# A change to a kernel

A Trainium2 kernel in Tile. Each change is traced through the code before it is run; then its result is given, and at the end why.

## The inputs

From the reference program:

~~~python
D_MODEL = 1024
BATCH = 1
SEQ = 512
DEPTH = 1
DEC_BATCH = 1
DEC_SEQ = 64
PAST_LEN = 256
CHUNK = 64
Q_BLOCK = 128
EPS = 1e-6
SSD_HEADS = 8
SSD_HEAD_DIM = 64
SSD_WIDTH = SSD_HEADS * SSD_HEAD_DIM
SSD_GROUPS = 2
D_STATE = 128
CONV_W = 4
CONV_DIM = SSD_WIDTH + 2 * SSD_GROUPS * D_STATE
MLA_HEADS = 8
QK_NOPE = 64
QK_ROPE = 32
V_HEAD = 64
Q_LORA = 256
KV_LORA = 128
MLA_WIDTH = MLA_HEADS * V_HEAD
ROPE_BASE = 10000.0
MIX_WIDTH = SSD_WIDTH + MLA_WIDTH
S_Z = SSD_WIDTH
S_XBC = S_Z + CONV_DIM
S_DT = S_XBC + SSD_HEADS
S_Q = S_DT + Q_LORA
IN_PROJ = S_Q + KV_LORA + QK_ROPE
D_FF = -(-(8 * D_MODEL) // (3 * 256)) * 256
kernel_name = "hybrid_ssd_mla_streaming_step"
~~~

The reference program's inputs, by name, type and shape:

~~~text
x_prompt: float32 [1, 512, 1024]
x_sample: float32 [1, 64, 1024]
cache_mla_ckv: float32 [1, 1, 256, 128]
cache_mla_krope: float32 [1, 1, 256, 32]
state_ssm: float32 [1, 1, 8, 64, 128]
state_conv: float32 [1, 1, 3, 1024]
w_in: float32 [1, 1024, 1960]
w_uq: float32 [1, 256, 768]
w_uk: float32 [1, 128, 8, 64]
w_uv: float32 [1, 128, 8, 64]
w_out: float32 [1, 1024, 1024]
norm_mix: float32 [1, 1024]
q_norm: float32 [1, 256]
kv_norm: float32 [1, 128]
ssd_norm: float32 [1, 512]
conv_w: float32 [1, 4, 1024]
conv_b: float32 [1, 1024]
dt_bias: float32 [1, 8]
a_log: float32 [1, 8]
d_skip: float32 [1, 8]
norm_ffn: float32 [1, 1024]
w_gate: float32 [1, 1024, 2816]
w_up: float32 [1, 1024, 2816]
w_down: float32 [1, 2816, 1024]
norm_final: float32 [1024]
~~~

## The kernel

This version passes the check below. Parts that the changes do not touch are left out, as marked.

~~~python
from contextlib import ExitStack
import numpy as np
import concourse.bacc as bacc
import concourse.bass as bass
import concourse.tile as tile
from concourse import mybir
from concourse.bass_utils import run_bass_kernel_spmd
from concourse._compat import with_exitstack
F32 = mybir.dt.float32
F32R = mybir.dt.float32r
AF = mybir.ActivationFunctionType
ALU = mybir.AluOpType
AX = mybir.AxisListType.X
PSUM = bass.MemoryType.PSUM
DRAM = bass.MemoryType.DRAM
P = 128
D = 1024
KT = D // P
TP, TS = 512, 64
T = TP + TS
TH = T // 2
PAST = 256
NKEY = T + PAST
H = 8
LQ, LKV = 256, 128
NOPE, ROPE, HD = 64, 32, 64
DFF = 2816
FT = DFF // P
FH = FT // 2
EPS = 1e-6
SCALE = (NOPE + ROPE) ** -0.5
UPW = 3 + TP + 3 + TS
LAST = 18
C_NM, C_NF, C_NL, C_QN, C_KN, C_SN = 0, 8, 16, 24, 26, 27
C_CW, C_CB, C_DS, C_DB, C_AL, C_N = 31, 63, 71, 75, 83, 91
WT_XBC, WT_Z = 0, 8
SM_M = 48
ORDER_CONV = "c3 c6 D c0 c2 U K R c4 c1 c5 c7 Q"
ORDER_SSD = "z0 a4 e4 b4 a0 z2 z1 s4 e0 a1 e1 z3 b0 P g4 s0 a2 g0 b1 s1 v0 v1 e2 a3 e3 g1 p0 b2 q00 k00 k01 q01 p1 k11 s2 b3 s3 g3 g2 k10 q10"
ORDER_ATT = "q11 N S03 y0 y1 y2 S01 S02 S00 S04 S13 y3 T00 X t0 S12 S11 T02 T01 F0 S14 p2 q20 V0 k20 k21 q21 S23 S10 W0 p3 T11 S24 S22 q30 F2 T12 T10 S21 k30 q31 k31 F3 S20 t1 V1 W1 S33 S32 T20 S30 t2 T21 T22 S34 V2 W2 T32 S31 F4 F5 F7 T31 T30 t3 F6 W3 V3"
ORDER_FFN = "O0 O1 Q0 G0 O2 x0 O3 Q1 Q3 O5 x1 Q2 O4 Q4 O6 x2 O7 Q5 x3 Q7 Q6"
@with_exitstack
def hybrid_layer_kernel(ctx: ExitStack, tc: tile.TileContext, a, o):
    nc = tc.nc
    pe, act, dve, pool, sp = nc.tensor, nc.scalar, nc.vector, nc.gpsimd, nc.sync
    def open_pool(name, **kw):
        p = tc.tile_pool(name=name, reuse_waits="tile", **kw)
        return p, p.__enter__()
    def close(p):
        p.__exit__(None, None, None)
    cst = ctx.enter_context(tc.tile_pool(name="cst", bufs=1))
    tpool = ctx.enter_context(tc.tile_pool(name="tpool", bufs=7))
    wpool = ctx.enter_context(tc.tile_pool(name="wpool", bufs=7))
    midp = ctx.enter_context(tc.tile_pool(name="midp", bufs=1))
    cpool = ctx.enter_context(tc.tile_pool(name="cpool", bufs=5))
    a_, apool = open_pool("apool", bufs=4)
    y_, ypool = open_pool("ypool", bufs=4, side="right")
    dpool = ctx.enter_context(tc.tile_pool(name="dpool", bufs=1, space=DRAM))
    psA_, psA = open_pool("psA", bufs=2, space=PSUM)
    def slot(pl, tag, name, **kw):
        return pl.tile([P, 2, T], F32, tag=tag, name=name, **kw)
    def tmp(name, w=T):
        return tpool.tile([P, UPW], F32, tag="t", name=name)[:, :w]
    def halves(ap):
        return ap.rearrange("p (a b) -> p a b", a=2)
    par = cst.tile([P, C_N], F32, name="par")
    act.dma_start(par, a["par"])
    act.preload_act_table_set("natural_log_exp_and_others")
    ident = cst.tile([P, P], F32, name="ident")
    upper = cst.tile([P, P], F32, name="upper")
    ones = cst.tile([P, P], F32, name="ones")
    pool.memset(ones, 1.0)
    epsb = cst.tile([P, 1], F32, name="epsb")
    pool.memset(epsb, EPS)
    nepsb = cst.tile([P, 1], F32, name="nepsb")
    pool.memset(nepsb, -0.5 * EPS)
    def col(c):
        return par[:, c : c + 1]
    wout = [wpool]
    def wslot(wp, name, dt=F32):
        return wp.tile([P, 1024], dt, tag="w", name=name)
    def split_weights(raw, name, wp=None):
        n = raw.shape[1]
        hi, lo = (wslot(wp or wout[0], f"{z}_{name}", F32R)[:, :n] for z in ("wh", "wl"))
        act.copy(hi, raw)
        dve.tensor_tensor(lo, raw, hi.bitcast(F32), ALU.subtract)
        return hi, lo
    def weights(src, n, name):
        raw = wslot(wpool, f"wr_{name}")
        sp.dma_start(raw[:, :n], src)
        return split_weights(raw[:, :n], name)
    def product(ps, terms, n, start=True, stop=True, m=P):
        last = len(terms) - 1
        for k, ((whi, wlo), (xhi, xlo)) in enumerate(terms):
            for i, (w, x) in enumerate(((whi, xhi), (whi, xlo), (wlo, xhi))):
                for hf in range(2):
                    pe.matmul(
                        ps[:m, hf, :n], w, x[:, hf * n : (hf + 1) * n],
                        start=start and k == 0 and i == 0, stop=stop and k == last and i == 2,
                    )
    def wk(w, k, m=P):
        return tuple(z[:, k * m : (k + 1) * m] for z in w)
    def hilo(s):
        r = s.bitcast(F32R)
        return r[:, 0], r[:, 1]
    def split_scaled(s, src, g):
        act.activation(s.bitcast(F32R)[:, 0], src, AF.Copy if g is None else AF.Identity, scale=1.0 if g is None else g)
        if g is None:
            dve.tensor_tensor(s.bitcast(F32R)[:, 1], src, s[:, 0], ALU.subtract)
        else:
            dve.scalar_tensor_tensor(s.bitcast(F32R)[:, 1], src, g, s[:, 0], ALU.mult, ALU.subtract)
    def sum_squares(ssq, src, first):
        if first:
            act.activation(ssq, src, AF.Square)
        else:
            q = tmp("sq", src.shape[1])
            act.activation(q, src, AF.Square)
            dve.tensor_tensor(ssq, ssq, q, ALU.add)
    def mm_tile(name):
        return psA.tile([P, 2, 512], F32, tag="mm", name=name)
    def channel_sums(ssq, ps):
        for hf in range(2):
            pe.matmul(ps[:, hf, :TH], ones, ssq[:, hf * TH : (hf + 1) * TH], start=True, stop=True)
        return ps
    def norm_steps(R, src, n, view=lambda z: z, eps=True):
        w = R.shape[1] if len(R.shape) == 2 else T
        y0, nv, u = (view(tmp(f"nr_{z}", w)) for z in "yvu")
        def first():
            act.activation(y0, src, AF.Ln, scale=1.0 / n, bias=epsb if eps else 0.0)
            dve.tensor_scalar(nv, src, -0.5 / n, -0.5 * EPS if eps else 0.0, ALU.mult, ALU.add)
            act.activation(y0, y0, AF.Exp, scale=-0.5)
            act.activation(u, y0, AF.Square)
        def second():
            dve.tensor_tensor(u, u, nv, ALU.mult)
            dve.scalar_tensor_tensor(R, u, 1.5, y0, ALU.add, ALU.mult)
        return first, second, nv
    def norm_half(R, src, n, view=lambda z: z):
        first, second, nv = norm_steps(R, src, n, view)
        first()
        second()
        return nv
    def norm_factor(R, ps, n):
        norm_half(halves(R), ps[:, :, :TH], n, halves)
    NF = 3
# ... lines 145 to 148 left out
    R1 = cst.tile([P, T], F32, name="R1")
    R1h = halves(R1)
    pss = [psS.tile([P, 2, 512], F32, name=f"ps_first{i}") for i in range(2)] + [mm_tile("ps_first2")]
# ... lines 152 to 154 left out
    xsd, bc, sz = (midp.tile([P, 4, T], F32, tag=z, name=z) for z in ("xsd", "bc", "sz"))
    xrs = []
    for k in range(KT):
# ... lines 158 to 160 left out
        wr = st.tile([P, NF * P], F32, tag="raw", name=f"wr_first{k}", bufs=KT)
        wh = st.tile([P, NF * P], F32R, tag="hi", name=f"wh_first{k}")
        wl = st.tile([P, NF * P], F32R, tag="lo", name=f"wl_first{k}")
# ... lines 164 to 177 left out
    ckv = ckp.tile([P, 2, NKEY], F32R, name="ckv")
    krall = ckp.tile([ROPE, NKEY], F32, name="krall")
    qk_, qkp = open_pool("qkp", bufs=1, side="right")
    qk_bufs = [
        (qkp.tile([100, 2, T], F32, name=f"qs{i}"), qkp.tile([100, 2, NKEY], F32, name=f"ks{i}")) for i in range(2)
# ... lines 183 to 186 left out
        for sign in (1, -1):
# ... lines 188 to 208 left out
    def small_ps(tag, name):
        return psb.tile([P, 512], F32, tag=tag, name=name)
    def norm_ps():
        return psb.tile([P, 2, 512], F32, tag="nm", name="ps_norm", bufs=1)
    def steps(order, **do):
        for z in order.split():
            do[z[0]](*(int(i) for i in z[1:]))
    def in_tile(t, m=P):
        w = weights(a["w_in"][t][:, : KT * m], KT * m, f"in{t}")
        ps = mm_tile(f"ps_in{t}")
        product(ps, [(wk(w, k, m), xs[k]) for k in range(KT)], TH, m=m)
        return ps[:m, :, :TH]
    k1, k2, kr1, kr2, kt, qt0, qt1 = (
        rotp.tile([P, T], F32, name=z) for z in ("k1", "k2", "kr1", "kr2", "kt", "qt0", "qt1")
    )
    wsm = rotp.tile([P, KT, SM_M], F32, name="w_small")
# ... lines 225 to 228 left out
        for hf in range(2):
# ... lines 230 to 233 left out
    for hf in range(2):
        cols = slice(hf * TH, (hf + 1) * TH)
# ... lines 236 to 256 left out
    NCH = 5
    NC8 = NCH * H
    g1 = lambda name, w=NC8: ckp.tile([P, w], F32, name=name)
    ch = lambda z: z.rearrange("p (c h) -> p c h", h=H)
    dt, e, s1, qq, acc = g1("dt"), g1("sp_e"), g1("sp_s"), g1("sp_q"), g1("sp_a")
    ea, dA, cum, ncum = g1("ea", H), g1("dA"), g1("cum"), g1("ncum")
    cumT = ckp.tile([NC8, P], F32, name="cumT")
    cumD = dpool.tile([NC8, P], F32, name="cumD")
    def step_sizes():
        pdt = small_ps("sc", "ps_dt")
# ... lines 267 to 289 left out
    def step_sums():
        pcum = small_ps("sc", "ps_cum")
        pe.matmul(pcum[:, :NC8], upper, dA, start=True, stop=True)
        dve.tensor_copy(cum, pcum[:, :NC8])
        dve.tensor_scalar(ncum, pcum[:, :NC8], -1.0, None, ALU.mult)
    def step_rows():
        pct = small_ps("sc", "ps_cumT")
        pe.transpose(pct[:NC8, :P], cum, ident)
        dve.tensor_copy(cumT, pct[:NC8, :P])
        pool.dma_start(cumD, cumT)
    hcw = cst.tile([P, 40], F32, name="hcw")
    dve.tensor_scalar(hcw, par[:, C_CW : C_CW + 40], 0.5, None, ALU.mult)
    hist = cst.tile([P, 8, 3], F32, name="hist")
    sp.dma_start(hist, a["state_convT"])
    nconv = cst.tile([P, 8, 6], F32, name="nconv")
    def conv_tile(t):
        ps = in_tile(WT_XBC + t)
        up = tmp(f"up{t}", UPW)
# ... lines 308 to 315 left out
        acc = tmp(f"cacc{t}", n)
# ... lines 317 to 319 left out
        th = tmp(f"cth{t}", n)
# ... lines 321 to 324 left out
    def k_rope():
        kr = (kr1, kr2)
        c16, s16 = cs[0:16, 0], cs[0:16, 1]
        for i, (f, g, op) in enumerate(((c16, s16, ALU.subtract), (s16, c16, ALU.add))):
            dve.tensor_tensor(kr[i][0:16], k1[0:16], f, ALU.mult)
            dve.tensor_tensor(kt[0:16], k2[0:16], g, ALU.mult)
            dve.tensor_tensor(kr[i][0:16], kr[i][0:16], kt[0:16], op)
            pool.dma_start(krall[i * 16 : i * 16 + 16, :T], kr[i][0:16])
        pool.dma_start(krall[:, T:], a["cache_kropeT"])
        pool.dma_start(o["kropeT"], krall[:, :T])
# ... lines 335 to 355 left out
    def bank(tag, name):
        return (psq if tag == "sc" else psh).tile([P, 512], F32, tag=tag, name=name, bufs={"sc": 3, "pp": 3, "hm": 2}[tag])
    def product_halves(terms, n, name, evac, hfs=(0, 1)):
        for hf in hfs:
            ps = bank("hm", f"{name}_{hf}")
            cols = slice(hf * n, (hf + 1) * n)
            for k, ((whi, wlo), (xhi, xlo)) in enumerate(terms):
                for i, (w, x) in enumerate(((whi, xhi), (whi, xlo), (wlo, xhi))):
                    pe.matmul(
                        ps[:, :n], w, x[:, cols], start=k == 0 and i == 0, stop=k == len(terms) - 1 and i == 2,
                    )
            evac(ps[:, :n], cols)
    def z_tile(t):
        w = weights(a["w_in"][WT_Z + t], 1024, f"z{t}")
        zh, th = tmp(f"zh{t}"), tmp(f"zt{t}")
        def evac(ps, cols):
            dve.scalar_tensor_tensor(zh[:, cols], ps, 0.5, R1[:, cols], ALU.mult, ALU.mult)
        product_halves([(wk(w, k), xs[k]) for k in range(KT)], TH, f"ps_z{t}", evac)
        act.activation(th, zh, AF.Tanh)
        dve.scalar_tensor_tensor(sz[:, t], th, 1.0, zh, ALU.add, ALU.mult)
    ssd_, sd = open_pool("ssd", bufs=2, side="right")
    hs = sd.tile([P, 512], F32, tag="hT", name="h_s0", bufs=3)
# ... lines 378 to 380 left out
    def chunk_a(c):
        L = P if c < 4 else TS
        t0 = c * P
        tk = slice(t0, t0 + L)
        cb = sd.tile([P, H, P], F32, tag="cumb", name=f"cumb{c}")
        sp.dma_start(cb, cumD[c * H : c * H + H].unsqueeze(0).to_broadcast([P, H, P]))
        el = sd.tile([P, H], F32, tag="el", name=f"el{c}")
        act.activation(el, cb[:, :, L - 1], AF.Exp)
        ecp = sd.tile([P, 4, P], F32, tag="ecp", name=f"ecp{c}")
# ... lines 390 to 395 left out
        xdt = sd.tile([P, 512], F32, tag="xdt", name=f"xdt{c}")
# ... lines 397 to 404 left out
        bt = sd.tile([P, 256], F32, tag="bt", name=f"bt{c}")
        act.copy(bt[:L], pb[:L, :256])
        half[c] = L, tk, cb, ecp, el, xdt, pb, bt
    def chunk_e(c):
        L, tk, cb, ecp, el, xdt, pb, bt = half.pop(c)
# ... lines 410 to 413 left out
        E = sd.tile([P, H, P], F32, tag="E", name=f"E{c}")
# ... lines 415 to 417 left out
        xw = sd.tile([P, 512], F32, tag="xw", name=f"xw{c}")
# ... lines 419 to 429 left out
        L, tk, ecp, el, xdt, bt, xw, wts = pre[c]
        yv = xsd[:, :, tk]
        py = bank("pp", f"ps_y{c}")
# ... lines 433 to 449 left out
    def chunk_s(c):
        L, tk, ecp, el, xdt, bt, xw, wts = pre.pop(c)
# ... lines 452 to 455 left out
        hn = sd.tile([P, 512], F32, tag="hT", name=f"h_{c}", bufs=3)
# ... lines 457 to 468 left out
    def gate(c):
        L = P if c < 4 else TS
        tk = slice(c * P, c * P + L)
        yv = xsd[:, :, tk]
        dve.tensor_tensor(yv, yv, sz[:, :, tk], ALU.mult)
        q = tmp(f"ysq{c}", 4 * L).rearrange("p (t l) -> p t l", t=4)
        act.activation(q, yv, AF.Square)
        ps = bank("pp", f"ps_g{c}")[:, :L]
        for t in range(4):
            pe.matmul(ps, ones, q[:, t], start=t == 0, stop=t == 3)
        act.copy(ssy[:, tk], ps)
    KTILES = [(i * P, P) for i in range(4)] + [(TP, TS), (T, P), (T + P, P)]
# ... lines 481 to 497 left out
        qs, ks = qk_bufs[p % 2]
# ... lines 499 to 504 left out
        def evac_q(ps, cols):
            for j in range(2):
                (dve.tensor_copy if j else act.copy)(qs[0:64, j, cols], ps[64 * j : 64 * j + 64])
        def evac_k(ps, cols):
            for j in range(2):
                act.copy(ks[0:64, j, cols], ps[64 * j : 64 * j + 64])
# ... lines 511 to 515 left out
    def table():
        tc.keep_in_program_order(act.preload_act_table_set("natural_log_exp_and_others"))
# ... lines 518 to 523 left out
    def soft(p, i, scs, nk):
        n = len(scs)
        mx = ap_.tile([P, 2], F32, tag="mx", name="mx", bufs=4)
        sm = ap_.tile([P, 2], F32, tag="sm", name="sm", bufs=4)
        pr = ap_.tile([P, n, nk], F32, tag=f"pr{i}", name=f"pr_{p}_{i}", bufs=2)
# ... lines 529 to 539 left out
        qs, ks = qks[p]
# ... lines 541 to 554 left out
    SBLOCKS = ((0, 0, TS), (1, TS, P), (2, TS + P, P))
    def turn(p, b0):
        bs = ((0,), (1,), (2, 3))[b0]
        w = sum(4 - b for b in bs) * P
        pt = ap_.tile([P, 2, w], F32, tag=f"pt{bs[0]}", name=f"pt{p}_{bs[0]}")
        for j in range(2):
            pp, k = bank("pp", f"ptp{p}_{bs[0]}_{j}"), 0
            for b in bs:
                pts[p, b, j] = pt[:, j, k : k + (4 - b) * P]
                for i in range(b, 4):
                    pe.transpose(pp[:, k : k + P], prs[p, i][:, j, b * P : b * P + P], ident)
                    k += P
            (dve.tensor_copy if j else act.copy)(pt[:, j], pp[:, :w])
    def turn_s(p):
        pt = ap_.tile([P, 3 * P], F32, tag="pts", name=f"pts{p}")
        pp = bank("pp", f"ptp{p}_s")
        for b, k0, kn in SBLOCKS:
            pe.transpose(pp[:kn, b * P : b * P + P], prs[p, 4][:, 0, k0 : k0 + kn], ident)
        act.copy(pt[:TS, :P], pp[:TS, :P])
        dve.tensor_copy(pt[:, P : 3 * P], pp[:, P : 3 * P])
        pts[p, 4] = pt
    def cat(p, pv, q):
        if p not in ocs:
            ocs[p] = slot(cpool, "c", f"cat_o{p}")
        o = ocs[p]
        act.copy(o.bitcast(F32R)[:, 0, q], pv)
        dve.tensor_tensor(o.bitcast(F32R)[:, 1, q], pv, o[:, 0, q], ALU.subtract)
    def values(p):
        pv = bank("pp", f"pv{p}")
        for b in range(4):
            for j in range(2):
                h = 2 * p + j
                pe.matmul(
                    pv[64 * j : 64 * j + 64, b * P :], V[b][:, h * HD : (h + 1) * HD], pts[p, b, j],
                    start=b == 0, stop=True, skip_group_check=b > 0,
                )
        cat(p, pv, slice(0, TP))
    def values_s(p):
        pv = bank("pp", f"pvs{p}")[:, :TS]
        for b, k0, kn in SBLOCKS:
            for j in range(2):
                h = 2 * p + j
                pe.matmul(
                    pv[64 * j : 64 * j + 64], V[4 + b][:kn, h * HD : (h + 1) * HD],
                    pts[p, 4][:kn, b * P + j * TS : b * P + j * TS + TS], start=b == 0, stop=b == 2,
                )
        cat(p, pv, slice(TP, T))
    w_o, begun = {}, set()
    def out_tile(hfs, t):
        terms = []
        for hf in hfs:
            if (hf, t // 2) not in w_o:
                w_o[hf, t // 2] = weights(a["w_out"][hf, t // 2], 1024, f"out{hf}_{t}")
            w = tuple(z[:, t % 2 * 512 : t % 2 * 512 + 512] for z in w_o[hf, t // 2])
            x = cat_y if hf == 0 else [hilo(ocs[k]) for k in range(4)]
            terms += [(wk(w, k), x[k]) for k in range(4)]
        begun.add(t)
        def evac(ps, cols):
            dve.tensor_tensor(x2[t][:, cols], ps, x2[t][:, cols], ALU.add)
        product_halves(terms, TH, f"ps_o{hfs[-1]}_{t}", evac)
    cat_y, x2, x2t = [], [], []
    Ry = tmp("Ry")
    def norm_y():
        for hf in range(2):
            cols = slice(hf * TH, (hf + 1) * TH)
            norm_half(Ry[:, cols], ssy[:, cols], 512)
    def cat_tile(t):
        dve.scalar_tensor_tensor(xsd[:, t], xsd[:, t], col(C_SN + t), Ry, ALU.mult, ALU.mult)
        s = slot(ypool, "a1", f"cat_y{t}")
        split_scaled(s, xsd[:, t], None)
        cat_y.append(hilo(s))
    def load_x2():
        for i2, tag in enumerate(("bc", "sz")):
            z = midp.tile([P, 4, T], F32, tag=tag, name=f"x2_{i2}")
            sp.dma_start(z, a["xT"][:, 4 * i2 : 4 * i2 + 4])
            x2t.append(z)
            x2.extend(z[:, j] for j in range(4))
    ocs = {}
    steps(
        ORDER_ATT, g=gate, N=norm_y, y=cat_tile, X=load_x2, S=scores, T=turn, t=turn_s, V=values, W=values_s,
        F=lambda t: out_tile((0,), t), **pairs,
# ... lines 636 to 640 left out
    w2pool = ctx.enter_context(tc.tile_pool(name="w2pool", bufs=11, reuse_waits="tile"))
    xop = ctx.enter_context(tc.tile_pool(name="xop", bufs=1, reuse_waits="tile"))
    fz = midp.tile([P, 4, T], F32, tag="xsd", name="fz")
# ... lines 644 to 647 left out
    def x_operands(kp):
        last = len(xops) == 3
        if last:
            close(y_)
            pl = ctx.enter_context(tc.tile_pool(name="xop_last", bufs=1, reuse_waits="tile"))
        z = (pl if last else xop).tile([P, 2, 7, TH], F32, name=f"xop{kp}")
# ... lines 654 to 666 left out
    def gu_weights(f):
        r1, r2, s1, s2 = (wslot((w2pool, wpool)[f > 0], f"gu{f}_{z}") for z in range(4))
        sp.dma_start(r2, a["w_gu"][f, :, 1])
        gu_dma.append(sp.dma_start(r1, a["w_gu"][f, :, 0]).ins)
        l, r = (lambda z: z[:, :512]), (lambda z: z[:, 512:])
        dve.tensor_tensor(l(s1), l(r2), r(r2), ALU.add)
        dve.tensor_tensor(l(s2), l(r2), l(r1), ALU.subtract)
        dve.tensor_tensor(r(s1), l(s1), l(r1), ALU.subtract)
        dve.tensor_tensor(r(s2), r(r1), r(s1), ALU.subtract)
        a22 = wslot(w2pool, f"gu{f}_a22", F32R)
        act.copy(l(a22), r(r2))
        out = {"A22": (l(a22), r(a22))}
        for names, w in (("A11", "A12"), r1), (("S1", "S2"), s1), (("S3", "S4"), s2):
            w = split_weights(w, f"gu{f}_{names[0]}", wp=w2pool)
            for i, n in enumerate(names):
                out[n] = tuple(z[:, 512 * i : 512 * i + 512] for z in w)
        dve.tensor_tensor(r(a22), r(r2), l(a22).bitcast(F32), ALU.subtract)
        return out
    w_gu, squared, gu_dma = {}, [], []
    def square(t):
        sum_squares(ss2, x2[t], not squared)
        squared.append(t)
    def prefetch(f):
        w_gu[f] = gu_weights(f)
    def last_out(t):
        hfs = (1,) if t in begun else (0, 1)
        if t == 6:
            with tc.issue_after(gu_dma[0]):
                out_tile(hfs, t)
        else:
            out_tile(hfs, t)
    steps(ORDER_FFN, G=prefetch, O=last_out, Q=square, x=x_operands)
    KPS = tuple(int(z[1]) for z in ORDER_FFN.split() if z[0] == "x")
    PRODUCTS = (("A11", XB11), ("A12", XB21), ("S4", XB22), ("A22", XT4), ("S1", XT1), ("S2", XT2), ("S3", XT3))
    def block_product(ps, w, i, kps=KPS, first=True, last=True, onto=False):
        n, xi = PRODUCTS[i - 1]
        for kp in kps:
            (whi, wlo), x = wk(w[n], kp), xops[kp][:, :, xi]
            for j, (p, q) in enumerate(((whi, x[:, 0]), (whi, x[:, 1]), (wlo, x[:, 0]))):
                pe.matmul(
                    ps, p, q, start=not onto and first and kp == kps[0] and j == 0,
                    stop=onto or (last and kp == kps[-1] and j == 2), skip_group_check=onto,
                )
    def fbank(tag, name):
        return bank(tag, name)[:, :TH]
    prod, Ri = {}, fz[:, 2]
    HC = [slice(hf * TH, (hf + 1) * TH) for hf in range(2)]
    def combine(i, ps, g, u):
        gl, gr, ul, ur = g[:, :TH], g[:, TH:], u[:, :TH], u[:, TH:]
        if i == 1:
            act.copy(gl, ps)
            return
        for out, other in {6: ((ul, gl),), 2: ((gl, gl),), 5: ((ur, ul),), 3: ((gr, ur),), 7: ((ur, ur), (ul, ul)), 4: ((ul, ul),)}[i]:
            dve.tensor_tensor(out, other, ps, ALU.add)
    ORDER = (1, 6, 2, 5, 3, 7, 4)
    def gu_first():
        f, w = 0, w_gu.pop(0)
        g, u = tmp(f"g{f}"), tmp(f"u{f}")
        b = [fbank(tag, f"ps_p0_{i}") for tag, i in zip(("sc", "pp", "sc", "pp", "sc", "pp", "hm"), ORDER)]
        for n, kp in enumerate(KPS[:3]):
            for ps, i in zip(b, ORDER):
                block_product(ps, w, i, [kp], n == 0, False)
        for ps, i in zip(b, ORDER):
            block_product(ps, w, i, KPS[3:], False)
            combine(i, ps, g, u)
        for hf in range(2):
            ps = fbank("hm", "ps_n2")
            pe.matmul(ps, ones, ss2[:, hf * TH : (hf + 1) * TH], start=True, stop=True)
            cols = HC[hf]
            nv = norm_half(R2[:, cols], ps, D)
            act.mul(ss3[:, cols], nv, -2.0 * D * EPS / P)
            dve.scalar_tensor_tensor(Ri[:, cols], nv, -2.0, R2[:, cols], ALU.mult, ALU.mult)
        dve.tensor_tensor(g, g, R2, ALU.mult)
        finish(f, g, u)
    def finish(f, g, u):
        act.activation(g, g, AF.Silu)
        dve.tensor_tensor(u, u, g, ALU.mult)
        s = slot(cpool, "c", f"pr{f}")
        split_scaled(s, u, None)
        prod[f] = hilo(s)
    def gu_steps(f):
        w = w_gu.pop(f) if f in w_gu else gu_weights(f)
        g, u = tmp(f"g{f}"), tmp(f"u{f}")
        gl, gr, ul, ur = g[:, :TH], g[:, TH:], u[:, :TH], u[:, TH:]
        x, y, z = fbank("sc", f"ps_x{f}"), fbank("pp", f"ps_y{f}"), fbank("pp", f"ps_z{f}")
        def m1():
            block_product(x, w, 1)
            act.copy(gl, x)
        def m6():
            block_product(x, w, 6, onto=True)
            act.copy(ul, x)
        def m7():
            block_product(z, w, 7)
            act.copy(ur, z)
        def m2():
            block_product(y, w, 2)
            dve.tensor_tensor(gl, y, gl, ALU.add)
            dve.tensor_tensor(gl, gl, R2[:, :TH], ALU.mult)
        def m5():
            block_product(x, w, 5, onto=True)
            dve.tensor_tensor(ur, x, ur, ALU.add)
        def m4():
            block_product(z, w, 4, onto=True)
            dve.tensor_tensor(ul, z, ul, ALU.add)
        def m3():
            block_product(x, w, 3, onto=True)
            dve.tensor_tensor(gr, x, R2[:, TH:], ALU.mult)
            finish(f, g, u)
        return m1, (m4, m3), (m6, m7, m2, m5)
    wout[0] = w2pool
    def down_terms(fs, t):
        w = weights(a["w_down"][t][:, fs[0] * P : (fs[-1] + 1) * P], len(fs) * P, f"d{fs[0]}_{t}")
        return [(wk(w, k), prod[f]) for k, f in enumerate(fs)]
    def down_half(ps, terms, cols, first=True, last=True):
        for k, ((whi, wlo), (xhi, xlo)) in enumerate(terms):
            for i, (w, x) in enumerate(((whi, xhi), (whi, xlo), (wlo, xhi))):
                pe.matmul(
                    ps, w, x[:, cols], start=first and k == 0 and i == 0, stop=last and k == len(terms) - 1 and i == 2,
                )
    def down(fs):
        for t in range(KT):
            terms = down_terms(fs, t)
            dn = tmp(f"dn{fs[0]}_{t}")
            for hf, cols in enumerate(HC):
                ps = fbank(("hm", "sc", "pp")[(2 * t + hf) % 3], f"ps_d{fs[0]}_{t}")
                down_half(ps, terms, cols)
                if fs[0] == 0:
                    dve.tensor_tensor(x2[t][:, cols], x2[t][:, cols], Ri[:, cols], ALU.mult)
                act.copy(dn[:, cols], ps)
            pool.dma_start(x2[t], dn, accum_op=ALU.add)
    CUTS = (0, 5, 10, 14, LAST, FT)
    PARTS = tuple(range(i, j) for i, j in zip(CUTS, CUTS[1:]))
    gu_first()
    late = ()
    for part in PARTS:
        for f in part:
            if f:
                first, rest, middle = gu_steps(f)
                for step in (first, *late, *middle):
                    step()
                late = rest
            if f == part[0] and f:
                for step in late:
                    step()
                late = ()
                down(prev)
        prev = part
    for step in late:
        step()
    tc.keep_in_program_order(act.preload_act_table_set("natural_log_exp_and_others"))
    NL = len(prev)
    wd = [weights(a["w_dlast"][i], 1024, f"dl{i}") for i in range(NL)]
    def last_terms(t):
        return [(wk(wd[(t * NL + k) // KT], (t * NL + k) % KT), prod[f]) for k, f in enumerate(prev)]
    R3 = R1
    sql = tmp("sq_last")
    parts = [slice(0, 320), slice(320, T)]
    def lbank(tag, name, i):
        return bank(tag, name)[:, : parts[i].stop - parts[i].start]
    def add(t, i, ps):
        y = x2[t][:, parts[i]]
        dve.tensor_tensor(y, ps, y, ALU.add)
    def gain(t, i):
        y = x2[t][:, parts[i]]
        act.activation(y, y, AF.Identity, scale=col(C_NL + t))
    def outs(i, t, r, rp):
        y = x2[t][:, parts[i]]
        if t == KT - 1:
            dve.scalar_tensor_tensor(y, y, col(C_NL + t), r, ALU.mult, ALU.mult)
        elif t in POOLS[i]:
            pool.tensor_tensor(y, y, rp, ALU.mult)
        else:
            dve.tensor_tensor(y, y, r, ALU.mult)
    SENDS = ((2, sp), (3, act), (4, sp), (5, act), (0, sp), (6, act), (7, sp), (1, act))
    def send(i, t, n, q):
        q.dma_start(o["yT"][:, t : t + n, parts[i]], x2t[t // 4][:, t % 4 : t % 4 + n, parts[i]])
    POOLS = ((), (0, 1))
    ORDERS = ((0, 4, 1, 5, 2, 3, 6, 7), (0, 2, 3, 1, 4, 5, 6, 7))
    OUTS = {3: (0, 1), 4: (2, 3), 5: (4,), 6: (5,), 7: (6, 7)}
    ps = [lbank(tag, f"ps_l0_{t}", 0) for t, tag in enumerate(("hm", "hm", "sc", "pp"))]
    for t in range(4):
        down_half(ps[t], last_terms(t)[:-1], parts[0], True, False)
    for t in range(KT):
        if t < 4:
            p = ps[t]
            down_half(p, last_terms(t)[-1:], parts[0], False, True)
        else:
            p = lbank(("hm", "sc", "pp")[t % 3], f"ps_l0_{t}", 0)
            down_half(p, last_terms(t), parts[0])
        add(t, 0, p)
        z = sql[:, parts[0]] if t == 1 else tmp("sq", parts[0].stop)
        act.activation(z, x2[t][:, parts[0]], AF.Square)
        if t < KT - 1:
            gain(t, 0)
        if t in (0, 2, 4):
            pool.tensor_tensor(ss3[:, parts[0]], ss3[:, parts[0]], z, ALU.add)
        elif t == KT - 1:
            for z in (sql[:, parts[0]], z):
# ... lines 865 to 868 left out
    BL = [slice(b, b + P) for b in range(0, W1, P)]
    def token_sums(ps, x, start, stop):
        for b, cols in enumerate(BL):
            pe.matmul(ps[:, b : b + 1], x[:, cols], ones[:, :1], start=start and b == 0, stop=stop and b == len(BL) - 1, skip_group_check=True)
    def done(i, r, rp):
        for k, t in enumerate(ORDERS[i]):
            yield lambda: outs(i, t, r, rp)
    with tc.manual_schedule(engines={pe.engine, dve.engine, pool.engine, act.engine}):
        pn0, pn1 = lbank("sc", "ps_n3_0", 0), bank("pp", "ps_n3_1")[:, : len(BL)]
        first, second, _ = norm_steps(pn0, pn0, D, eps=False)
        q = []
        sent = [set(), set()]
        def out(i, k, r, rp):
            t = ORDERS[i][k]
            outs(i, t, r, rp)
            sent[i].add(t)
            if i == 0 and t ^ 1 in sent[i]:
                send(i, t & 6, 2, sp)
# ... lines 887 to 907 left out
        first, second, _ = norm_steps(Rt, pn1, D, eps=False)
# ... lines 909 to 911 left out
        for _ in range(5):
            pe.matmul(warm[:, :P], ones, ones, start=True, stop=True)
        pr1 = [lbank("sc", f"ps_r3_{z}", 1) for z in range(2)]
        for b, cols in enumerate(BL):
            if b:
                act.mul(diag[:, cols], ident, Rt[:, b : b + 1])
            else:
                dve.tensor_scalar(diag[:, cols], ident, Rt[:, b : b + 1], None, ALU.mult)
        for z in pr1:
            for cols in BL:
                pe.matmul(z[:, cols], ones, diag[:, cols], start=True, stop=True)
        act.copy(R3[:, parts[1]], pr1[1])
        for k in range(KT):
            out(1, k, pr1[0], R3[:, parts[1]])
        for t, q in SENDS:
            send(1, t, 1, q)
    close(psH_)
    close(psQ_)
    issue_in_order(tc, nc)
def _places(text):
    for z in text.split():
        a, _, b = z.partition("-")
        yield from range(int(a), int(b or a) + 1)
def issue_in_order(tc, nc):
    engines = {"PE": nc.tensor, "DVE": nc.vector, "ACT": nc.scalar, "POOL": nc.gpsimd, "SP": nc.sync}
    info = mybir.DependencyInfo(mybir.DependencyClass.NoSync, mybir.DependencyReason.DATA)
    for name, text in ISSUE.items():
        made = [i for i in nc.cur_bb.bb.instructions if i.engine == engines[name].engine]
        order = list(_places(text))
        for a, b in zip(order, order[1:]):
            tc.add_manual_dep(made[b], made[a].name, info, reason="issue order")
ISSUE = {
# ... lines 944 to 957 left out
1342-1343 1348-1355 1344-1347 1322-1341 1356-1511 1572 1512-1559 1575-1576 1560-1571 1577 1596-1598 1578 1573-1574
1593 1584-1585 1579 1581-1583 1602-1604 1623-1625 1594-1595 1614 1586 1605-1606 1590-1592 1611-1613 1632-1634
1587-1589 1608-1610 1607 1580 1599-1601 1620-1622 1641 1626-1628 1647-1648 1629-1631 1649 1642-1643 1615-1616
1635-1637 1617-1619 1638-1640 1653 1656 1658-1667 1644-1646 1650-1652 1654-1655 1668-1669 1657 1682 1694-1705
1683-1693 1670-1681 1730-1741 1706-1729 1742-1748 1754-1766 1749-1751 1778-1789 1767-1777 1752-1753 1790-1824 1850
1825 1862-1873 1838-1847 1851-1852 1886-1887 1853-1861 1826-1828 1848-1849 1829-1831 1898-1902 1832-1837 1874-1885
1888-1892 1903-1909 1893-1897 1910-1939 1946-1957 1940-1945 1958-1993 2018 2030-2041 1994-2005 2093-2094 2019-2029
2006-2017 2095-2099 2054-2065 2042-2053 2078-2090 2066-2068 2091-2092 2100-2107 2069-2076 2123 2077 2108-2122 2124
""",
    "DVE": """
1 0 2-3 48 4-5 7 6 9 12 8 10-11 13-15 17 16 18-20 23 21-22 49 24 58 25 30 26 85 27-29 31-34 67-68 106 36 69 108 37 105
# ... lines 969 to 978 left out
356 353 361 368 377 354 370-371 369 372 375-376 373-374 382 390 378 384 383 385-386 379 389 387 380 397 388 381 393
405 395 391 396 398 394 392 400 399 401 403 402 420 406 404 408 407 409 412 410 417 414 411 413 418 462 416 421 423
419 464 425 422 424 415 433 431 426 432 429 428 427 438 430 434 469 463 436 435 437 439 442 441 443 466 440 444 451
465 446 467-468 452-453 445 447 455 454 448 473 475 456 477 476 474 457 472 470 478 458 449 479 488 459 490 485 492
480 489 491 471 450 503 481 505 493-494 482 460 495 487 500 507 504 496 506 518 461 508 502 510 556 509 512 483 525
511 497 520 519 501 522 486 484 559 521 515 513 517 544 523-524 498 530 537-538 527 541 516 526 499 540 528 514 529
532 547 543 546 549 533 552 539 534 561 550 531 553 563 562 564 535
""",
    "ACT": """
0-5 8 6-7 10 9 13 11 14 12 15 17-18 16 21 19 24 20 23 40 22 25 44 26-27 51 28-33 48-49 55 34-35 37 36 59 50 41-42
# ... lines 989 to 993 left out
208 203 216 233 217 197 204-205 210 213 225 219 232 220 239 206 222 241 223 221 240 228 242-243 224 270 234 229 227
230 237 236 271 231 244 235 247 238 245 248-251 246 256 254 260 253 261 255 258 262 257 264 252 266 265 263 267-268
277 269 259 272-276 283 279-281 284 286 282 278 292 285 290 287 289 288 301 291 293 295 294 297 299 296 300 302-303
298 308 304-305 309 306 311 328 307 310 315-316 312-314 329 317 330 318-319 331 335 320-324 332 336 334 333 325 337
339 338 344-345 342 346 343 326 347-348 353-355 352 351 327 356-357 362 340 363 360 358 341 361 364-366 349 373 376
350 359 379 370 367 369 368 382 385 388 371 391 394
""",
    "POOL": """
0-3 7 18 28 4 8 5 9 6 10 26 11 27 12 29 13-17 20-23 19 24-25 31 30 32-42 53 55 57 59 54 56 58 60 43-52 61-68 101-105
""",
    "SP": """
11-14 16 15 17-20 23 22 25 21 24 31 26 32 39-40 36 33 38 41-42 37 43-47 55 77 62 79 54 56 58 63 81 57 60 59 61 68 66
# ... lines 1006 to 1008 left out
def _tables():
    inv = (1.0 / (10000.0 ** (np.arange(0, ROPE, 2, dtype=np.float32) / np.float32(ROPE)))).astype(np.float32)
    pos = np.concatenate([np.arange(TP), PAST + np.arange(TS)]).astype(np.float32)
    ang = (pos[None, :] * inv[:, None]).astype(np.float32)
    cs = np.stack([np.cos(ang), np.sin(ang)], axis=1).astype(np.float32)
    return np.tile(cs, (H, 1, 1))
def _layout(v):
    c = np.ascontiguousarray
    f = lambda n: np.asarray(v[n])
    ins = {}
    x = np.concatenate([f("x_prompt")[0], f("x_sample")[0]], axis=0)
# ... lines 1020 to 1022 left out
    def tile_k(cols):
        m = cols.shape[1]
        r = np.zeros((P, KT * P), cols.dtype)
        r[:, : KT * m] = cols.reshape(KT, P, m).transpose(1, 0, 2).reshape(P, KT * m)
        return r
    sm = np.zeros((D, SM_M), w.dtype)
    sm[:, 0:16] = w[:, k0 + LKV : k0 + LKV + 16]
    sm[:, 32:48] = w[:, k0 + LKV + 16 : k0 + LKV + 32]
    sm[:, 16:24] = w[:, d0 : d0 + H]
    first = [w[:, k0 : k0 + LKV]] + [w[:, q0 + P * i : q0 + P * i + P] for i in range(2)]
    ins["w_first"] = c(np.concatenate(first, axis=1).reshape(KT, P, 3 * P).transpose(1, 0, 2))
    ins["w_small"] = c(sm.reshape(KT, P, SM_M).transpose(1, 0, 2))
    blocks = [w[:, x0 + P * i : x0 + P * i + P] for i in range(8)]
    blocks += [w[:, z0 + P * i : z0 + P * i + P] for i in range(4)]
    ins["w_in"] = np.stack([tile_k(b) for b in blocks])
    wq = f("w_uq")[0].reshape(2, P, H, NOPE + ROPE)
    wuk = f("w_uk")[0].reshape(LKV, H * NOPE)
# ... lines 1040 to 1047 left out
    ins["w_out"] = c(f("w_out")[0].reshape(2, 4, P, 4, 2, P).transpose(0, 3, 2, 4, 1, 5).reshape(2, 4, P, 1024))
    g = f("w_gate")[0].reshape(KT, P, FT, P).transpose(2, 1, 0, 3)
    u = f("w_up")[0].reshape(KT, P, FT, P).transpose(2, 1, 0, 3)
    eo = lambda z: np.concatenate([z[:, :, 0::2].reshape(FT, P, 512), z[:, :, 1::2].reshape(FT, P, 512)], axis=2)
# ... lines 1052 to 1060 left out
    ins["par"] = c(np.concatenate([
# ... lines 1062 to 1065 left out
        np.tile(f("dt_bias")[0], (P, 1)), np.tile(f("a_log")[0], (P, 1)),
# ... lines 1067 to 1071 left out
_OUTS = {
    "yT": (P, KT, T), "ckvT": (LKV, T), "kropeT": (ROPE, T), "ssm_pT": (P, 512), "ssm_sT": (P, 512), "convT": (P, 8, 6),
}
def kernel(**inputs):
    ins = _layout(inputs)
    nc = bacc.Bacc("TRN2", target_bir_lowering=False, num_devices=1)
    a = {n: nc.dram_tensor(f"in_{n}", z.shape, mybir.dt.from_np(z.dtype), kind="ExternalInput").ap() for n, z in ins.items()}
    o = {n: nc.dram_tensor(f"out_{n}", s, F32, kind="ExternalOutput").ap() for n, s in _OUTS.items()}
# ... lines 1080 to 1092 left out
~~~

## The check

Each version is built for the chip and then run in the instruction-level simulator with its race detector on. The run must end, and the outputs must be finite and agree with the reference within bounds. A version can fail by a data race, a semaphore race, a deadlock, NaN or inf, wrong values, a read of memory that it has not written, or a refusal by the build. The simulator fills memory that was never written with NaN and refuses most reads of bytes that still belong to an earlier tile. Tile gives a tile its slot at its first write; tiles of one tag take their slots in the order in which the code first writes them, while other ready work may be reordered; a deadlock over slots is found when the kernel is built. The race detector takes semaphore waits and drains, with what follows from them, as order. Queue order serves between TensorE's matmuls and transposes, except in the row-tile case below; on another engine it does not order a compute instruction's write after an earlier compute instruction's read, whatever the distance. It also counts as data races, when nothing orders them, two engines on one PSUM bank and 32-partition quadrant, reads included; two matmuls from different row tiles of one tiling mode into one bank and quadrant; and two Pool instructions in which different Q7 cores both read or both write the same 16 partitions, the cores being counted from each operand's start partition. A wait on an engine's compute instruction covers its earlier compute instructions. Most reads of SBUF or PSUM bytes last written under another tensor's name are refused, padding included.

## Change 1, to the kernel above

~~~diff
--- before.py
+++ after.py
@@ -740,10 +740,41 @@
         finish(f, g, u)
     def finish(f, g, u):
         act.activation(g, g, AF.Silu)
+        if f in PAIRED:
+            finish_pair(f, g, u)
+            return
         dve.tensor_tensor(u, u, g, ALU.mult)
         s = slot(cpool, "c", f"pr{f}")
         split_scaled(s, u, None)
         prod[f] = hilo(s)
+    raw_pair, pair_ops, pair_tiles = {}, {}, []
+    def finish_pair(f, g, u):
+        k, second = f // 2, f % 2
+        if not second:
+            raw_pair[k] = slot(cpool, "c", f"up{k}")
+        b = raw_pair[k]
+        dve.tensor_tensor(b[:, second], u, g, ALU.mult)
+        if not second:
+            return
+        if len(pair_tiles) < 2:
+            pair_tiles.append(midp.tile([P, 4, T], F32, tag=("bc", "sz")[len(pair_tiles)], name=f"pair{k}"))
+        z = pair_tiles[(k - 1) % 2].rearrange("p a b -> p (a b)").bitcast(F32R)
+        b = b.rearrange("p a (h n) -> p (a h) n", h=2)
+        d13, d4 = tmp(f"d13_{k}").rearrange("p (a n) -> p a n", a=2), tmp(f"d4_{k}", TH).unsqueeze(1)
+        dve.tensor_tensor(d13, b[:, 0:2], b[:, 1:4:2], ALU.subtract)
+        dve.tensor_tensor(b[:, 1], d13[:, 1], b[:, 0], ALU.subtract)
+        dve.tensor_tensor(d4[:, 0], b[:, 1], b[:, 2], ALU.add)
+        bh, bl = (slot(cpool, "c", f"{n}{k}").bitcast(F32R).rearrange("p a (h n) -> p (a h) n", h=2) for n in ("uph", "upl"))
+        th, tl = (z[:, 3 * TH * i : 3 * TH * i + 3 * TH].rearrange("p (a n) -> p a n", a=3) for i in range(2))
+        ops = {}
+        for raw, hi, lo, names in (
+            (b, bh, bl, ("B11", "T2", "B21", "B22")), (d13, th[:, 0:2], tl[:, 0:2], ("T1", "T3")), (d4, th[:, 2:], tl[:, 2:], ("T4",)),
+        ):
+            act.copy(hi, raw)
+            dve.tensor_tensor(lo, raw, hi.bitcast(F32), ALU.subtract)
+            for i, n in enumerate(names):
+                ops[n] = hi[:, i], lo[:, i]
+        pair_ops[k] = ops
     def gu_steps(f):
         w = w_gu.pop(f) if f in w_gu else gu_weights(f)
         g, u = tmp(f"g{f}"), tmp(f"u{f}")
@@ -774,28 +805,106 @@
             finish(f, g, u)
         return m1, (m4, m3), (m6, m7, m2, m5)
     wout[0] = w2pool
-    def down_terms(fs, t):
-        w = weights(a["w_down"][t][:, fs[0] * P : (fs[-1] + 1) * P], len(fs) * P, f"d{fs[0]}_{t}")
-        return [(wk(w, k), prod[f]) for k, f in enumerate(fs)]
+    acc = [dpool.tile([KT, P, T], F32, name=f"acc{i}") for i in range(2)]
     def down_half(ps, terms, cols, first=True, last=True):
         for k, ((whi, wlo), (xhi, xlo)) in enumerate(terms):
             for i, (w, x) in enumerate(((whi, xhi), (whi, xlo), (wlo, xhi))):
                 pe.matmul(
                     ps, w, x[:, cols], start=first and k == 0 and i == 0, stop=last and k == len(terms) - 1 and i == 2,
                 )
-    def down(fs):
+    def down_plain(fs):
+        n = 1024 // (len(fs) * P)
         for t in range(KT):
-            terms = down_terms(fs, t)
-            dn = tmp(f"dn{fs[0]}_{t}")
+            if t % n == 0:
+                raw = wslot(wpool, f"wr_d{t}")
+                sp.dma_start(
+                    raw.rearrange("p (t c) -> p t c", t=n),
+                    a["w_down"][t : t + n][:, :, fs[0] * P : (fs[-1] + 1) * P].rearrange("t p c -> p t c"),
+                )
+                w = split_weights(raw, f"d{t}")
+            terms = [(wk(w, t % n * len(fs) + k), prod[f]) for k, f in enumerate(fs)]
+            dn = tmp(f"dn{t}")
             for hf, cols in enumerate(HC):
-                ps = fbank(("hm", "sc", "pp")[(2 * t + hf) % 3], f"ps_d{fs[0]}_{t}")
+                ps = fbank(("hm", "sc", "pp")[(2 * t + hf) % 3], f"ps_d{t}")
                 down_half(ps, terms, cols)
-                if fs[0] == 0:
-                    dve.tensor_tensor(x2[t][:, cols], x2[t][:, cols], Ri[:, cols], ALU.mult)
                 act.copy(dn[:, cols], ps)
-            pool.dma_start(x2[t], dn, accum_op=ALU.add)
-    CUTS = (0, 5, 10, 14, LAST, FT)
+            pool.dma_start(acc[1][t], dn)
+            dve.tensor_tensor(x2[t], x2[t], Ri, ALU.mult)
+            pool.dma_start(acc[0][t], x2[t])
+    DOWN = {
+        1: (0, 4, "B11"), 2: (0, 5, "B21"), 3: (1, 6, "B22"), 4: (0, 1, "T4"), 5: (1, 0, "T1"), 6: (1, 4, "T2"), 7: (1, 2, "T3"),
+    }
+    def down_steps(fs, m):
+        ks = [f // 2 for f in fs[::2]]
+        blocks = lambda z: z.rearrange("p (c n) -> p c n", n=P)
+        raw, sums = wslot(wpool, f"wr_d{fs[0]}_{m}"), wslot(wpool, f"ws_d{fs[0]}_{m}")
+        r, q = blocks(raw), blocks(sums)
+        sp.dma_start(
+            raw.rearrange("p (t c) -> p t c", t=2),
+            a["w_down"][2 * m : 2 * m + 2][:, :, fs[0] * P : (fs[-1] + 1) * P].rearrange("t p c -> p t c"),
+        )
+        four = lambda z: z.rearrange("p (a b) n -> p a b n", a=2)
+        dve.tensor_tensor(
+            four(q[:, 0:4]), r[:, 0:4:2].unsqueeze(1).to_broadcast([P, 2, 2, P]), four(r[:, 1:7])[:, :, 0:3:2], ALU.add,
+        )
+        dve.tensor_tensor(q[:, 4:6], q[:, 0:2], r[:, 4:8:2], ALU.add)
+        dve.tensor_tensor(q[:, 6:8], q[:, 4:6], r[:, 5:8:2], ALU.add)
+        w = []
+        for z, b0 in ((r, 1), (q, 0)):
+            hi, lo = (blocks(wslot(w2pool, f"d{fs[0]}_{m}_{len(w)}{i}", F32R)) for i in "hl")
+            act.copy(hi[:, b0:], z[:, b0:])
+            dve.tensor_tensor(lo[:, b0:], z[:, b0:], hi.bitcast(F32)[:, b0:], ALU.subtract)
+            w.append((hi, lo))
+        x, y, z = (fbank(tag, f"ps_d{fs[0]}_{m}") for tag in ("sc", "pp", "hm"))
+        def product_of(i, ps, onto=False):
+            src, b0, name = DOWN[i]
+            hi, lo = w[src]
+            for n, k in enumerate(ks):
+                b = b0 + (n if src else 2 * n)
+                xhi, xlo = pair_ops[k][name]
+                for j, (p, v) in enumerate(((hi[:, b], xhi), (hi[:, b], xlo), (lo[:, b], xhi))):
+                    pe.matmul(
+                        ps, p, v, start=not onto and n == 0 and j == 0, stop=onto or (n == len(ks) - 1 and j == 2),
+                        skip_group_check=onto,
+                    )
+        db, dd = (stage[i][m % 2] for i in range(2))
+        da, dc = (tmp(f"{z}{fs[0]}_{m}") for z in ("da", "dc"))
+        L, R = HC
+        t0, t1 = 2 * m + 1, 2 * m
+        def put(out, ps, sign=1.0):
+            (act.copy(out, ps) if sign > 0 else act.mul(out, ps, sign))
+        def send(i, out, src):
+            pool.dma_start(out, src, accum_op=ALU.add)
+        def m1():
+            product_of(1, x)
+            put(dd, x)
+            send(0, acc[0][t0][:, L], dd)
+        def m6():
+            product_of(6, x, True)
+            put(db[:, L], x, -1.0)
+        def m7():
+            product_of(7, z)
+            put(dc[:, R], z)
+        def m2():
+            product_of(2, y)
+            put(da[:, L], y)
+        def m5():
+            product_of(5, x, True)
+            put(db[:, R], x, -1.0)
+            send(0, acc[0][t1], db)
+        def m4():
+            product_of(4, z, True)
+            put(dc[:, L], z)
+            send(1, acc[1][t1], dc)
+        def m3():
+            product_of(3, x, True)
+            put(da[:, R], x)
+            send(1, acc[1][t0], da)
+        return m1, (m4, m3), (m6, m7, m2, m5)
+    CUTS = (0, 2, 6, 10, 14, LAST, FT)
+    PAIRED = range(2, LAST)
     PARTS = tuple(range(i, j) for i, j in zip(CUTS, CUTS[1:]))
+    stage = []
     gu_first()
     late = ()
     for part in PARTS:
@@ -806,14 +915,31 @@
                     step()
                 late = rest
             if f == part[0] and f:
-                for step in late:
-                    step()
-                late = ()
-                down(prev)
+                if prev[0] in PAIRED:
+                    if not stage:
+                        stage.extend(((fz[:, 0], fz[:, 2]), (fz[:, 3, :TH], fz[:, 3, TH:])))
+                    for m in range(KT // 2):
+                        first, rest, middle = down_steps(prev, m)
+                        for step in (first, *late, *middle):
+                            step()
+                        late = rest
+                else:
+                    for step in late:
+                        step()
+                    late = ()
+                    down_plain(prev)
         prev = part
     for step in late:
         step()
     tc.keep_in_program_order(act.preload_act_table_set("natural_log_exp_and_others"))
+    x2.clear()
+    for i2, tag in enumerate(("bc", "sz")):
+        x2t[i2] = z = midp.tile([P, 4, T], F32, tag=tag, name=f"sum_{i2}")
+        rows = lambda i, n: acc[i][n].rearrange("t p c -> p t c")
+        sp.dma_start(z, rows(0, slice(4 * i2, 4 * i2 + 4)))
+        for j in (0, 2):
+            pool.dma_start(z[:, j : j + 2], rows(1, slice(4 * i2 + j, 4 * i2 + j + 2)), accum_op=ALU.add)
+        x2.extend(z[:, j] for j in range(4))
     NL = len(prev)
     wd = [weights(a["w_dlast"][i], 1024, f"dl{i}") for i in range(NL)]
     def last_terms(t):
@@ -959,10 +1085,7 @@
 1593 1584-1585 1579 1581-1583 1602-1604 1623-1625 1594-1595 1614 1586 1605-1606 1590-1592 1611-1613 1632-1634
 1587-1589 1608-1610 1607 1580 1599-1601 1620-1622 1641 1626-1628 1647-1648 1629-1631 1649 1642-1643 1615-1616
 1635-1637 1617-1619 1638-1640 1653 1656 1658-1667 1644-1646 1650-1652 1654-1655 1668-1669 1657 1682 1694-1705
-1683-1693 1670-1681 1730-1741 1706-1729 1742-1748 1754-1766 1749-1751 1778-1789 1767-1777 1752-1753 1790-1824 1850
-1825 1862-1873 1838-1847 1851-1852 1886-1887 1853-1861 1826-1828 1848-1849 1829-1831 1898-1902 1832-1837 1874-1885
-1888-1892 1903-1909 1893-1897 1910-1939 1946-1957 1940-1945 1958-1993 2018 2030-2041 1994-2005 2093-2094 2019-2029
-2006-2017 2095-2099 2054-2065 2042-2053 2078-2090 2066-2068 2091-2092 2100-2107 2069-2076 2123 2077 2108-2122 2124
+1683-1693 1670-1681 1730-1741 1706-1729 1742-1748 1754-1766 1749-1751 1778-1789 1767-1777 1752-1753 1790-1825
 """,
     "DVE": """
 1 0 2-3 48 4-5 7 6 9 12 8 10-11 13-15 17 16 18-20 23 21-22 49 24 58 25 30 26 85 27-29 31-34 67-68 106 36 69 108 37 105
@@ -979,10 +1102,8 @@
 356 353 361 368 377 354 370-371 369 372 375-376 373-374 382 390 378 384 383 385-386 379 389 387 380 397 388 381 393
 405 395 391 396 398 394 392 400 399 401 403 402 420 406 404 408 407 409 412 410 417 414 411 413 418 462 416 421 423
 419 464 425 422 424 415 433 431 426 432 429 428 427 438 430 434 469 463 436 435 437 439 442 441 443 466 440 444 451
-465 446 467-468 452-453 445 447 455 454 448 473 475 456 477 476 474 457 472 470 478 458 449 479 488 459 490 485 492
-480 489 491 471 450 503 481 505 493-494 482 460 495 487 500 507 504 496 506 518 461 508 502 510 556 509 512 483 525
-511 497 520 519 501 522 486 484 559 521 515 513 517 544 523-524 498 530 537-538 527 541 516 526 499 540 528 514 529
-532 547 543 546 549 533 552 539 534 561 550 531 553 563 562 564 535
+465 446 467-468 452-453 445 447 455 454 448 473 475 456 477 476 474 457 472 470 478 458 449 479 488 459 490 485 480
+489 491 471 450 481-482 460 487 461 483 486 484
 """,
     "ACT": """
 0-5 8 6-7 10 9 13 11 14 12 15 17-18 16 21 19 24 20 23 40 22 25 44 26-27 51 28-33 48-49 55 34-35 37 36 59 50 41-42
@@ -995,11 +1116,10 @@
 230 237 236 271 231 244 235 247 238 245 248-251 246 256 254 260 253 261 255 258 262 257 264 252 266 265 263 267-268
 277 269 259 272-276 283 279-281 284 286 282 278 292 285 290 287 289 288 301 291 293 295 294 297 299 296 300 302-303
 298 308 304-305 309 306 311 328 307 310 315-316 312-314 329 317 330 318-319 331 335 320-324 332 336 334 333 325 337
-339 338 344-345 342 346 343 326 347-348 353-355 352 351 327 356-357 362 340 363 360 358 341 361 364-366 349 373 376
-350 359 379 370 367 369 368 382 385 388 371 391 394
+339 338 342-343 326-327 340-341
 """,
     "POOL": """
-0-3 7 18 28 4 8 5 9 6 10 26 11 27 12 29 13-17 20-23 19 24-25 31 30 32-42 53 55 57 59 54 56 58 60 43-52 61-68 101-105
+0-3 7 18 28 4 8 5 9 6 10 26 11 27 12 29 13-17 20-23 19 24-25 31 30 32-42 53 55 57 59 54 56 58 60 43-52 61-68
 """,
     "SP": """
 11-14 16 15 17-20 23 22 25 21 24 31 26 32 39-40 36 33 38 41-42 37 43-47 55 77 62 79 54 56 58 63 81 57 60 59 61 68 66
~~~

### Trace

1. The diff, hunk by hunk.
 - `finish`: an early exit to `finish_pair` for f in `PAIRED`. It takes cpool tag "c" slots (`up`, `uph`, `upl`), midp tags "bc"/"sz" (`pair{k}`), and tpool `d13`, `d4`.
 - `down_terms`/`down` become `down_plain` and `down_steps`. They touch DRAM tiles `acc0`/`acc1` [8,128,576], wpool and w2pool slots, banks "sc"/"pp"/"hm", and staging in `fz`.
 - `CUTS` becomes (0,2,6,10,14,18,22), and `PAIRED` is 2..17.
 - Driver loop: `stage` views of `fz`, with interleaved `late` steps.
 - Tail: `x2` and `x2t` are rebuilt from `acc`.
 - `ISSUE`: the PE, DVE, ACT and POOL lists are shortened.

2. Activation algebra. `b` is [P,4,288] with blocks eL, eR, oL, oR (even f, odd f). `d13[0]` = eL-eR (T1) and `d13[1]` = eR-oR (T3). Then `dve.tensor_tensor(b[:, 1], d13[:, 1], b[:, 0], ALU.subtract)` makes T2 = eR-oR-eL, and d4 = T2+oL = T4. eR is read into d13 before it is overwritten. The names ("B11","T2","B21","B22") match the blocks afterwards.

3. Weight algebra. `raw` holds r0..r3 = tile 2m for four f, and r4..r7 = tile 2m+1. Call a=r0, b=r1, c=r4, d=r5 for n=0. `four(r[:,1:7])[:, :, 0:3:2]` gives r1,r3 / r4,r6. So q0=a+b and q1=r2+r3, q2=a+c and q3=r2+r6, q4=a+b+c, q6=a+b+c+d. For n=1, src 0 advances two blocks and src 1 advances one, which agrees with these positions. `hi[:, b0:]` leaves block 0 of r unwritten. The src 0 indices are 4, 5, 1 plus 2n, so block 0 is never read.

4. Do the seven products give the four outputs?
 - t0=2m+1, left: dd = c·eL and da[L] = d·oL. Correct.
 - x after m6: c·eL+(a+b+c)(eR-oR-eL). x after m5, adding (a+b)(eL-eR): c·eR-(a+b+c)oR. x after m3, adding (a+b+c+d)oR: c·eR+d·oR, which is t0 right, in da[R].
 - z after m7: (a+c)(eR-oR). Then dc[R]-x5 = a·eR+b·oR, which is t1 right.
 - dc[L] adds b(eR-oR-eL+oL). With -x6 this leaves a·eL+b·oL, which is t1 left.
 All four agree, signs included.

5. PSUM accumulation. `product_of(1, x)` has start only at n=0, j=0. The `onto` products use start=False on the same full [128,288] footprint. The Trainium skill's PSUM page says a matmul without first_mm adds where the bits are set, and that a synchronised read in mid-group is allowed. ACT's read of x between m1 and m6 is an access to one tile, for which Tile generates the wait. m+1 starts its own x before m's m4 and m3. Two x tiles fit three "sc" slots, and one z at a time fits two "hm" slots, so no live bank is restarted.

6. Does tag "c" (5 slots) deadlock? pr0, pr1, up1, uph1, upl1 fill five. `down_plain` frees pr0 and pr1, which serve up2 and uph2. up1 is dead after its split and serves upl2. At f=6, `first, *late, *middle` runs finish(6) inside down m=0, and up3 takes up2's slot. uph3 comes with finish(7) in f=8's turn, after down m=3's late steps ran in f=7's turn. At part 18 to 21, pr18 takes up8's slot, and pr19 follows the down. The sequence closes.

7. w2pool, 11 slots. `gu_weights` writes 7 and a down group 4. At gu_weights(7), down m=3 still holds 4, so 7+4=11. At gu(6) into down m=0, gu(6)'s late m4 and m3 hold A22 plus the S3/S4 pair, 3 slots, plus 4. Down m to m+1 needs 8. The maximum equals the pool. wpool needs two raws per m against 7. In tpool, g7, u7, g8, d13, d4, dc, da make seven at the worst, and dc/da need only their DMAs to end.

8. midp tags. pair1 takes "bc" while `x2_0` sits there. Its first write is in finish(3), during f=4's turn. The last accesses to x2 are `dve.tensor_tensor(x2[t], x2[t], Ri, ALU.mult)` and `pool.dma_start(acc[0][t], x2[t])` in f=2's turn, so the release comes earlier in program order. pair2 takes "sz". k=3 reuses the tile object of k=1; finish(7) follows the last product of k=1. Bounds: 6·288=1728 of 2304 words.

9. DRAM accumulators. `down_plain` writes every `acc[0][t]` and `acc[1][t]`, t=0..7, in full before any accumulate. The DMA page warns that an accumulate beside another access of the same bytes loses data unless the earlier completion is awaited. These are pool tiles, so overlapping writes carry Tile's waits. The tail's `sp.dma_start(z, rows(0, ...))` reads acc[0] under its own name, and the accumulate from acc[1] writes z after it. All these accumulates are on gpsimd, the SWDGE queue that the page requires.

10. `down_plain` for (0,1): n=4, two loads, four tiles of 256 columns each. `t % n * len(fs) + k` gives blocks 0..7, and at t=4 a new raw is loaded. Dest and source are both [128,4,256].

11. Operand legality. The broadcast add has free dims 2,2,128 with one zero step; all operands start at partition 0. The r32 operands of the matmuls are written as F32R by `act.copy` and DVE. `d4` as [P,1,288] matches `th[:, 2:]`. Names: `acc` is rebound after `step_sizes` has run, `conv_tile` has a local `acc`, and `PAIRED` is set before `gu_first()`.

12. `stage` takes fz[:,0], fz[:,2] and both halves of fz[:,3] from f=6 on. fz[:,2] is `Ri`, last read in `down_plain`. `R2` and `ss3` stay live: `m2` and `m3` read R2, and the tail reads `ss3[:, parts[0]]`. Where ss2, ss3 and R2 lie is in lines 644 to 647, which are left out. Only fz[:,1] escapes staging, so one of the two live rows must lie outside fz. The printed lines neither show an overlap nor exclude it.
 Staging reuse at m+2: ACT overwrites db while the accumulate of m may still read it, and that write-after-read inside fz is tracked.

13. ISSUE. Old POOL entries 101-105 follow 32 down DMAs (four parts times eight, 69 to 100), whose count changes; the new list stops at 68. The ACT ending `342-343 326-327 340-341` is the old list with entries above 343 removed. DVE likewise keeps entries up to 491, and PE up to 1825. A subsequence of a consistent order creates no new cycle, and data waits do not come from these lists. Part of the SP list is not shown.

14. Loop end: f=21's m4 and m3 run before the tail, so prod[18..21] exist for `last_terms`, and NL stays 4. `x2t[i2] = z` refreshes what `send` reads, and `x2.clear()` precedes the refill of eight views.

15. Weighing: the algebra, slots and DRAM order close. The riskiest access is the staging in `fz`; it closes for Ri by `down_plain` running before `stage.extend`, but the place of `ss3` is unseen. Were it fz[:,3], the final norm would be wrong. No printed line shows a fault, so the forecast is a pass.

Verdict before the run: it passes the check (chance of passing: 71 in 100).

### Result

The version deadlocked.

~~~text
DeadlockException: Deadlock detected!
Tile gu4_1_3841 (needed by I-3844, InstDMACopy from kernel.py::669) is waiting for a slot of tag 'w' of pool 'wpool' (bufs=7); all of that tag's slots are held by gu2_1_3417, gu3_0_3744, gu3_1_3745, gu3_2_3746, gu3_3_3747, wr_d0_3572, wr_d4_3658.
If the tiles on a line above must be live at the same time, raise bufs= for their tag or give some of them another tag.
  line 1200, in kernel: with tile.TileContext(nc, schedule_with_timeline_sim=True) as tc:
~~~

## Trying a fix

The message says that gu4_1 waits for a wpool slot while gu2_1, gu3_0 to gu3_3, wr_d0 and wr_d4 hold all seven. The DVE list numbers instructions in program order. Counted back from its groups of eight, gu2's weight work is 473-480 and f=2's m5 is 487. Formerly 488-495 were gu3's weights. With the new CUTS, f=2's m4 add is 488, m3 489, the pair product 490 and d0's low split 491. The trimmed list still puts 488 before 480, which reads gu2_1 to write A22's low half. But 488 needs m4's matmuls, which need that half: a cycle. gu2_1 stays held, and so does wr_d0, read by 491 behind 480. The list can stop at 487. More wpool buffers would leave the cycle. ACT stops at 343; PE's 1802-1825 remain in a sound order.

~~~diff
--- before.py
+++ after.py
@@ -1103,6 +1103,6 @@
 405 395 391 396 398 394 392 400 399 401 403 402 420 406 404 408 407 409 412 410 417 414 411 413 418 462 416 421 423
 419 464 425 422 424 415 433 431 426 432 429 428 427 438 430 434 469 463 436 435 437 439 442 441 443 466 440 444 451
-465 446 467-468 452-453 445 447 455 454 448 473 475 456 477 476 474 457 472 470 478 458 449 479 488 459 490 485 480
-489 491 471 450 481-482 460 487 461 483 486 484
+465 446 467-468 452-453 445 447 455 454 448 473 475 456 477 476 474 457 472 470 478 458 449 479 459 485 480
+471 450 481-482 460 487 461 483 486 484
 """,
     "ACT": """
~~~

Every DVE number left names the same instruction as before the change, in the same relative order, so 480 no longer waits behind 488. The freed instructions 488-491 follow their data and slots alone. Risks remain: the SP list is partly unseen and may name loads past the new cut, w2pool reaches its full eleven, and the row of ss3 against the fz staging is not printed. A pass is still more likely than not. Chance of passing: 72 in 100.

The patched version passed the check.

The pass confirms that the four stale DVE entries, 488-491, caused the deadlock and that no second fault hid behind it. The patch cures it and leaves the algebra, tiles and interleaving alone; it gives up only a fixed place for those four instructions. Their positions were inferred from the list's groups, since earlier lines are left out. PE's 1802-1825 also changed meaning and stay in the list. Nothing ran on a chip.

## Why change 1 failed

`made = [i for i in nc.cur_bb.bb.instructions if ...]` picks instructions by position alone. A kept number therefore pins whatever now stands there, and the chain adds its edges to the data dependencies. Before the change 488-491 were gu3's one sum and three differences, which do not depend on the f=2 work listed behind them. The same entries close a second cycle: 490 is listed before 485, yet its product needs Silu of the g that 485 adds to.

On a chip. The build stops while the instructions are being ordered, so no program exists and nothing reaches a chip.

The trace in hindsight. Step 13 went wrong. It noted that "DVE likewise keeps entries up to 491" and closed with "A subsequence of a consistent order creates no new cycle". That assumes each number still names the same instruction, which was never counted. Step 15's "No printed line shows a fault" is false for the same reason: the kept DVE entries are printed, and their groups of eight can be counted.

Eight DVE instructions per `gu_weights`, three for m2 and m5, and four for m4 and m3 with a plain `finish` would have shown where the kept list outruns the unchanged program. The trace's own step 6 follows the new order of late steps but never takes it to the ISSUE list.

Step 7 also counted too little: "wpool needs two raws per m against 7" ignores the four wpool tiles that each `gu_weights` with f > 0 takes beside them. That sum is not the cause, as the patched version passes with seven slots, but it left the pool named in the message only partly counted.

To carry over. When a change moves, inserts or removes instructions in a kernel whose issue order is a list of positions, recount each engine's positions up to the first place where its sequence differs. Every kept number past that point must be checked against the instruction it now names and that instruction's data dependencies.
